# A change to a kernel

A Trainium2 kernel in raw Bass. Each change is traced through the code before it is run; then its result is given, and at the end why.

## The inputs

From the reference program:

~~~python
D_MODEL = 1024
BATCH = 1
SEQ = 512
DEPTH = 1
DEC_BATCH = 8
DEC_SEQ = 1
PAST_LEN = 4096
PAGE_SIZE = 128
N_META = 16
MLA_HEADS = 8
Q_LORA = 384
KV_LORA = 256
NOPE_DIM = 64
ROPE_DIM = 32
V_DIM = 64
ROPE_THETA = 10000.0
Q_BLOCK = 128
RET_HEADS = 4
RET_DK = 128
RET_DV = 128
RET_CHUNK = 128
D_FF = 2816
CONV_W = 3
LN_EPS = 1e-5
RMS_EPS = 1e-6
ALPHA = (2 * DEPTH) ** 0.25
BETA = (8 * DEPTH) ** -0.25
IN_SIZES = (Q_LORA, KV_LORA, ROPE_DIM, RET_HEADS * RET_DK, RET_HEADS * RET_DK, RET_HEADS * RET_DV, RET_HEADS * RET_DV, D_MODEL, D_MODEL)
N_IN = Q_LORA + KV_LORA + ROPE_DIM + 2 * RET_HEADS * RET_DK + 2 * RET_HEADS * RET_DV + 2 * D_MODEL
kernel_name = 'mla_retention_convffn_hybrid_step'
~~~

The reference program's inputs, by name, type and shape:

~~~text
x_prompt: float32 [1, 512, 1024]
x_sample: float32 [8, 1, 1024]
cache_kv_latent: float32 [1, 320, 128, 256]
cache_k_rope: float32 [1, 320, 128, 32]
state_retention: float32 [1, 8, 4, 128, 128]
state_ffn_conv: float32 [1, 8, 2, 2816]
page_table: int32 [8, 32]
meta_tokens: float32 [16, 1024]
ln0_g: float32 [1024]
ln0_b: float32 [1024]
w_in: float32 [1, 1024, 4768]
q_norm_g: float32 [1, 384]
kv_norm_g: float32 [1, 256]
w_uq: float32 [1, 384, 8, 96]
w_uk: float32 [1, 256, 8, 64]
w_uv: float32 [1, 256, 8, 64]
ret_gn_g: float32 [1, 512]
w_attn_out: float32 [1, 512, 1024]
w_ret_out: float32 [1, 512, 1024]
w_o: float32 [1, 1024, 1024]
ln1_g: float32 [1, 1024]
ln1_b: float32 [1, 1024]
w_ffn_in: float32 [1, 1024, 5632]
conv_w: float32 [1, 3, 2816]
conv_b: float32 [1, 2816]
w_ffn_out: float32 [1, 2816, 1024]
ln2_g: float32 [1, 1024]
ln2_b: float32 [1, 1024]
~~~

## The kernel

This version passes the check below. Parts that the changes do not touch are left out, as marked.

~~~python
from contextlib import ExitStack, contextmanager
import numpy as np
import concourse.bass as bass
from concourse import mybir
ALU = mybir.AluOpType
ACT = mybir.ActivationFunctionType
F32 = mybir.dt.float32
F32R = mybir.dt.float32r
I32 = mybir.dt.int32
AX = mybir.AxisListType.X
P = 128
D = 1024
KT = D // P
SEQ, META, DEC = 512, 16, 8
# ... lines 15 to 18 left out
HEADS, NOPE, ROPE, VD = 8, 64, 32, 64
QD_ = NOPE + ROPE
QL, KVL = 384, 256
RH, RD = 4, 128
# ... lines 23 to 26 left out
NCH = 8
# ... lines 28 to 34 left out
SLOT_W = 256
# ... lines 36 to 38 left out
def shape_constants():
# ... lines 40 to 46 left out
    rc, rs = rope_rows(RD // 2)
    mc, ms = rope_rows(ROPE // 2)
    c = {"ret_rope": np.stack([rc, rs], 1), "mla_rope": np.concatenate([mc, ms], 0)}
# ... lines 50 to 76 left out
    for g in range(4):
        for j in range(2 * HEADS):
            m[32 * g + j, 26 + HEADS * g + j % HEADS] = 1.0
    c["small"] = m
    return c
class Count:
    def __init__(self, sem, step=1, start=0):
        self.sem, self.step, self.n, self.term, self.inside = sem, step, start, 0, False
    def add(self, k=1):
        assert not k or not Count.looping or self.inside, f"not declared in the loop: {self.sem}"
        self.n += k
    def after(self, k=1):
        self.add(k)
        assert self.n > 0, f"a wait against zero: {self.sem}"
        return self.term + self.n * self.step
    looping = False
@contextmanager
def loop(eng, count, per):
    with eng.Fori(0, count) as i:
        begun = {}
        for c, k in per.items():
            begun[c], c.term, c.inside = c.n, i * (k * c.step), True
        Count.looping = True
        yield i
        Count.looping = False
        bad = {str(c.sem): (c.n - begun[c], k) for c, k in per.items() if c.n - begun[c] != k}
        assert not bad, f"counts per iteration differ (found, declared): {bad}"
    for c, k in per.items():
        c.n += (count - 1) * k
        c.term, c.inside = 0, False
def build(nc, ins, outs):
    ctx = ExitStack()
    with ctx:
# ... lines 110 to 124 left out
        WH = fixed("w_hi", [P, 2, 8, SLOT_W], F32R)
        WL = fixed("w_lo", [P, 2, 8, SLOT_W], F32R)
# ... lines 127 to 131 left out
        SMALL = fixed("small_consts", [P, 58])
# ... lines 133 to 137 left out
        QS = fixed("q_sample", [P, HEADS, DEC])
# ... lines 139 to 145 left out
        IDX = fixed("page_rows", [P, DEC, NCH + 1], I32)
        IDB = fixed("page_rows_now", [P, 2, NCH + 1], I32)
        CN8 = fixed("latent_new_T", [P, 2, DEC])
# ... lines 149 to 172 left out
        (CTOK, QN, CNT, MR, KRT, KRO, UQ, UK, TQ, QT, KTB, VB, UKT, SG), e2 = plan(
            32768, ("c_tok", [P, NT, KVL]), ("q_lat", [P, 3, COLS]), ("c_lat", [P, 2, COLS]),
            ("mla_rope", [P, COLS]), ("k_rope_T", [P, COLS]), ("k_rope_tok", [P, NT, ROPE]),
            ("w_uq", [P, 3, 2, P]), ("w_uk", [P, 2, P]), ("rope_tmp", [P, 2, COLS]), ("q_heads", [P, 2, COLS]),
            ("k_heads", [P, 2, COLS]), ("v_pair", [P, NT, P]), ("w_uk_T", [P, 2, 2, P]),
            ("gate_out", [P, 2, 2, COLS]))
        (QSQ, RIN), _ = plan(e2, ("lat_sq", [P, 3, COLS]), ("lat_rms", [P, COLS]))
        (EX, SD, PTS), e3 = plan(e2, ("probs", [P, 2, 528]), ("diag", [P, 2, P]), ("probs_T", [P, 2, NT, P]))
        (PGC,), _ = plan(0, ("pages_c", [P, 2, NPAGES, KVL]))
        (CTX, QAB, UV), _ = plan(e3, ("c_tok0", [T0, KVL]), ("q_abs", [P, 2, DEC, HEADS]), ("w_uv", [P, 2, 512]))
        assert PGC.shape[2] * KVL * 4 == 32768
        (PGR, RTT, SCB, PB, PHL, QRB, SSM, OL, SPART, OPART, QB), e4 = plan(
            65536, ("pages_r", [P, 2, NPAGES, ROPE]), ("rope_T", [P, NCH, P]),
            ("scores", [P, 2, 33, HEADS]), ("p_sample", [P, 2, 33, HEADS]), ("p_parts", [P, 32, 2 * HEADS], F32R),
            ("q_rope_blocks", [P, DEC, 4, HEADS]), ("sm", [P, 2, 40]), ("o_lat", [P, 2, HEADS, DEC]),
            ("score_parts", [P, 2, 512]), ("out_parts", [2 * HEADS, KVL]), ("q_parts", [P, 2, 224], F32R))
# ... lines 189 to 194 stand in the diff
            ("attn_lo", [P, 4, COLS], F32R), ("ret_hi", [P, 4, COLS], F32R), ("ret_lo", [P, 4, COLS], F32R),
            ("gates", [P, 2, 2, COLS]))
        YK = at("y_tok", 84000, [P, NT, D])
        assert e5 <= 84000
        XF1 = at("x1_feat", 0, [P, KT, COLS])
        GB1 = at("ln1_gb", 68608, [P, 2, D])
        NH = FFN_TILES[0]
        (FH, FL, AB, ACC, GL, HF), e6 = plan(
            0, ("ffn_hi", [P, NH, COLS], F32R), ("ffn_lo", [P, NH, COLS], F32R), ("a_rows", [P, 2, 2 + META + SEQ]),
            ("conv_acc", [P, 2, COLS]), ("gelu", [P, 2, COLS]), ("h_f32", [P, 2, COLS]))
        (GB2, CST), e7 = plan(e6, ("ln2_gb", [P, 2, D]), ("conv_out", [P, 3, P]))
        assert e7 <= 84000, e7
        assert KT * COLS * 4 == 2 * 4 * COLS * 4
        PS = ctx.enter_context(nc.psum_tensor("PS", [P, 8, 512], F32))
        def pair(p, lo=0, hi=P):
# ... lines 210 to 221 left out
        names = ("consts_landed consts2_landed vectors_T_ready stats_ready std_ready x_normed ln_turned x_hi_ready "
# ... lines 223 to 227 left out
                 "rope_pages0 rope_pages1 rope_turned rope_back chunk_turned ct_act ct_dve chunk_scored q_parts parts_back page_hi page_split p_hi p_split o_parts lat_turned s_full s_bank_free mx_ready mx_turned "
                 "dg_ready mx_spread shifted exp_s sum_ready sum_spread rs_ready pv_chunk pv_full olat_ready a_s_full "
# ... lines 230 to 234 left out
        s_pg = [[sem(f"pages_landed{j}_{c}") for c in range(NCH)] for j in range(2)]
        S = sems
# ... lines 237 to 256 left out
        def evac_cols(t):
            c0, r = tile_cols(t)
            return slice(c0, c0 + r), r
# ... lines 260 to 263 left out
        def _(sp):
# ... lines 265 to 268 left out
            def slot(par, parts, first=False):
                if not first:
                    sp.wait_ge(raw_free.sem, raw_free.after())
                for dst, src in parts:
                    sp.dma_start(dst, src).then_inc(s_win[par], 16)
            def cols_slot(n, w, c0, c1, nk=8, k0=0, first=False):
                par = n % 2
                slot(par, [(RAW[:, par, 0:nk, 0:P], w[:, k0:k0 + nk, bass.ds(c0, P)]),
# ... lines 277 to 298 left out
            sp.dma_start(SMALL[:], consts["small"].ap()).then_inc(c2, 16)
# ... lines 300 to 356 left out
            store(outs[2][0, 0, 0:META, :], CTX[DEC:T0, :])
            store(outs[2][0, 0, META:, :].rearrange("(t p) c -> p t c", p=P), CTOK[:, 1:NT, :])
            store(outs[6][0, :, 0, :], CTX[0:DEC, :])
# ... lines 360 to 428 left out
        def _(pool):
# ... lines 430 to 451 left out
            def chunk(par, c):
                nc.gpsimd.indirect_dma_start(
                    out=PGC[:, par, 4 * c:4 * c + 4, :].rearrange("p r c -> p (r c)"), out_offset=None,
                    in_=lat_rows, in_offset=bass.IndirectOffsetOnAxis(ap=IDB[:, par, c:c + 1], axis=0)
                ).then_inc(s_pg[par][c], 16)
            def rope_page(par):
                nc.gpsimd.indirect_dma_start(
                    out=PGR[:, par, :, :].rearrange("p r c -> p (r c)"), out_offset=None, in_=rope_rows,
                    in_offset=bass.IndirectOffsetOnAxis(ap=IDB[:, par, NCH:NCH + 1], axis=0)
# ... lines 461 to 464 left out
            for c in range(NCH):
# ... lines 466 to 473 left out
            for c in range(NCH):
                chunk(1, c)
            s_full, page_split = Count(S["s_full"]), Count(S["page_split"])
            with loop(pool, 3, {chain: 2, s_full: 2, page_split: 2 * NCH}) as i:
                for par in range(2):
                    pool.wait_ge(s_full.sem, s_full.after())
# ... lines 480 to 482 left out
                    for c in range(NCH):
                        pool.wait_ge(page_split.sem, page_split.after())
# ... lines 485 to 503 left out
        def _(act):
# ... lines 505 to 509 left out
            def hi(n, nk=8, first=False):
# ... lines 511 to 514 left out
                nc.scalar.activation(WH[:, par, 0:nk], RAW[:, par, 0:nk], ACT.Copy).then_inc(s_whi, 1)
            def to_features(dst, g0, b0, early_hi=None):
                for t in range(NT):
# ... lines 518 to 526 left out
                    nc.scalar.activation(XH[:, :, cols], dst[:, :, cols], ACT.Copy).then_inc(S["x_hi_ready"], 1)
# ... lines 528 to 537 left out
            def swap(scale):
                for lo in (0, 64):
                    ins_ = nc.scalar.activation(two(SW[lo:lo + 64, :]), pair(0, 64 - lo, 128 - lo), ACT.Copy,
                                                scale=scale)
                ins_.then_inc(S["swap_ready"], 1)
            def centred():
                act.wait_ge(fa[2].sem, fa[2].after())
                nc.scalar.activation(two(OC[:]), pair(2), ACT.Copy)
# ... lines 546 to 549 left out
            def ret_head(prev, n_next):
                if prev:
                    hi(1)
                act.wait_ge(fa[0].sem, fa[0].after())
                if prev:
# ... lines 555 to 557 left out
                nc.scalar.activation(two(RV[:]), pair(1), ACT.Copy).then_inc(s_free[1], 1)
                if prev:
# ... lines 560 to 563 left out
                if prev:
# ... lines 565 to 567 left out
                if prev:
# ... lines 569 to 584 left out
            nc.scalar.activation(two(QN[:, 0, :]), pair(0), ACT.Copy).then_inc(s_free[0], 1)
            act.wait_ge(done.sem, done.after())
            nc.scalar.activation(two(QN[:, 1, :]), pair(1), ACT.Copy).then_inc(s_free[1], 1)
            act.wait_ge(fa[0].sem, fa[0].after())
            nc.scalar.activation(two(QN[:, 2, :]), pair(0), ACT.Copy).then_inc(chain.sem, 1)
# ... lines 590 to 598 left out
            nc.scalar.activation(two(CNT[:, 0, :]), pair(0), ACT.Copy).then_inc(s_free[0], 1)
            act.wait_ge(done.sem, done.after())
            nc.scalar.activation(two(CNT[:, 1, :]), pair(1), ACT.Copy).then_inc(chain.sem, 1)
# ... lines 602 to 605 left out
            nc.scalar.activation(two(QSQ[:, 2, :]), pair(3), ACT.Sqrt, bias=EPS[:, 1:2], scale=1.0 / KVL
# ... lines 607 to 642 left out
            def probs_back(t):
                act.wait_ge(probs_turned.sem, probs_turned.after())
                r = tile_cols(t)[1]
                if t:
                    k = min(t, 3)
                    nc.scalar.activation(PTS[:, 0, 1:k + 1, :], PS[:, 4, P:(k + 1) * P].rearrange(
                        "p (k c) -> p k c", k=k), ACT.Copy)
                nc.scalar.activation(PTS[0:META, 0, 0, 0:r], PS[0:META, 4, 0:r], ACT.Copy).then_inc(S["pt_act"], 1)
# ... lines 651 to 663 left out
            with loop(act, 4, {landed[0]: 2, landed[1]: 2, reuse: 2, done: 2, gate_full: 6, stored[0]: 1,
                               stored[1]: 1, nmax: NT, probs_turned: NT, turn_free: 4}) as p:
                gate_pair(p)
            for j in range(2):
                act.wait_ge(stored[j].sem, stored[j].after(1))
            hi(N_MERGE + 1, 4)
            ct, scored, shifted = Count(S["chunk_turned"]), Count(S["chunk_scored"]), Count(S["shifted"])
            rope_t, exp_s, pv = Count(S["rope_turned"]), Count(S["exp_s"]), Count(S["pv_chunk"])
            def chunk_hi(c):
                act.wait_ge(ct.sem, ct.after())
                if c >= 2:
                    act.wait_ge(scored.sem, scored.after())
                j = c % 2
                nc.scalar.activation(CTH[:, j].rearrange("p a b -> p (a b)"),
                                     PS[:, 2 * j:2 * j + 2, :].rearrange("p a b -> p (a b)"), ACT.Copy
                                     ).then_inc(S["ct_act"], 1)
# ... lines 680 to 722 stand in the diff
            nc.scalar.activation(BH[:], BT[:], ACT.Copy).then_inc(S["ab_hi"], 1)
            m_added = Count(S["m_added"])
            def merge(jj, nk_next0, nk_next1):
                act.wait_ge(done.sem, done.after())
                hi(N_MERGE + 2, nk_next0)
                act.wait_ge(done.sem, done.after())
                hi(N_MERGE + 3, nk_next1)
                act.wait_ge(m_added.sem, m_added.after())
                nc.scalar.activation(MH[:, bass.ds(jj * 2, 2), :], GG[:, 0], ACT.Copy, scale=0.5
                                     ).then_inc(S["m_hi"], 1)
            with loop(act, 3, {landed[0]: 2, landed[1]: 2, reuse: 2, done: 2, m_added: 1}) as jj:
                merge(jj, 4, 4)
            merge(3, 8, 8)
            def out_pair(jj, more):
                act.wait_ge(fa[0].sem, fa[0].after())
                nc.scalar.activation(two(TT[:, bass.ds(jj * 4, 1), :].rearrange("p a c -> p (a c)")), pair(0),
                                     ACT.Copy).then_inc(s_free[0], 1)
                act.wait_ge(done.sem, done.after())
                nc.scalar.activation(two(TT[:, bass.ds(jj * 4 + 1, 1), :].rearrange("p a c -> p (a c)")), pair(1),
                                     ACT.Copy).then_inc(s_free[1], 1)
                hi(N_O)
                act.wait_ge(fa[2].sem, fa[2].after())
                nc.scalar.activation(two(TT[:, bass.ds(jj * 4 + 2, 1), :].rearrange("p a c -> p (a c)")), pair(2),
                                     ACT.Copy).then_inc(s_free[2], 1)
                act.wait_ge(done.sem, done.after())
                nc.scalar.activation(two(TT[:, bass.ds(jj * 4 + 3, 1), :].rearrange("p a c -> p (a c)")), pair(3),
                                     ACT.Copy).then_inc(s_free[3], 1)
# ... lines 750 to 757 left out
            def conv_start(m, f):
# ... lines 759 to 762 left out
                nc.scalar.activation(AB[:, m, 2:2 + HALF - DEC], PS[:, 2 * m, DEC:HALF], ACT.Copy)
                nc.scalar.activation(AB[:, m, 2 + HALF - DEC:], PS[:, 2 * m + 1, 0:HALF], ACT.Copy).then_inc(chain.sem, 1)
                chain.add()
                nc.scalar.activation(CSP[:, bass.ds(f, 1), :].rearrange("p a c -> p (a c)"),
                                     PS[:, 2 * m + 1, HALF - 2:HALF], ACT.Copy)
                nc.scalar.activation(css(f), PS[:, 2 * m, 0:DEC].rearrange("p (k r) -> p k r", k=2),
                                     ACT.Copy).then_inc(s_free[m], 1)
# ... lines 770 to 775 left out
            for part, nf in enumerate(FFN_TILES):
                f0 = sum(FFN_TILES[:part])
                def ffn_in_pair(i, next_a, next_b):
# ... lines 779 to 784 left out
                    for m in range(2):
                        act.wait_ge(h_ready.sem, h_ready.after())
                        nc.scalar.activation(FH[:, bass.ds(i * 2 + m, 1), :].rearrange("p a c -> p (a c)"), HF[:, m],
                                             ACT.Copy).then_inc(S["h_hi"], 1)
# ... lines 789 to 798 left out
                def out_cols(jj, hi_a, hi_b):
                    act.wait_ge(done.sem, done.after())
                    hi_a()
                    if not last:
                        act.wait_ge(fa[0].sem, fa[0].after())
                        nc.scalar.activation(two(TT[:, bass.ds(jj * 2, 1), :].rearrange("p a c -> p (a c)")), pair(0),
                                             ACT.Copy).then_inc(s_free[0], 1)
                    act.wait_ge(done.sem, done.after())
                    if not last:
                        nc.scalar.activation(two(TT[:, bass.ds(jj * 2 + 1, 1), :].rearrange("p a c -> p (a c)")),
                                             pair(1), ACT.Copy).then_inc(s_free[1], 1)
                    hi_b()
                per = {landed[0]: 2, landed[1]: 2, reuse: 2, done: 2}
                if not last:
                    per[fa[0]] = 1
                with loop(act, 3, per) as jj:
# ... lines 815 to 822 left out
        def _(dve):
# ... lines 824 to 828 left out
            def lo(n, nk=8):
                par = n % 2
                dve.wait_ge(whi.sem, whi.after())
                V.tensor_tensor(WL[:, par, 0:nk], RAW[:, par, 0:nk], WH[:, par, 0:nk].bitcast(F32), ALU.subtract
                                ).then_inc(s_wsplit, 1)
            def norm_tiles(x):
                for t in range(NT):
                    r = tile_cols(t)[1]
                    if x is XK:
# ... lines 838 to 886 left out
            def head_const(h, c0, n):
                return HC[:, bass.ds(h, 1), c0:c0 + n].rearrange("p a c -> p (a c)")
            C_KD, C_KD0, C_G1, C_GP = (2 * P + T0 + j for j in range(4))
            def outputs_back(h):
                dve.wait_ge(fd[3].sem, fd[3].after())
                V.tensor_copy(OT[:, DEC:T0], PS[:, 7, DEC:T0])
                V.tensor_copy(OT[:, T0:], PS[:, 6, :])
                dve.wait_ge(fd[2].sem, fd[2].after())
                dve.wait_ge(state_landed.sem, state_landed.after())
                V.scalar_tensor_tensor(ST[:].rearrange("p (a b) v -> p a (b v)", a=2),
                                       ST[:].rearrange("p (a b) v -> p a (b v)", a=2), head_const(h, C_G1, 1),
                                       PS[:, 4:6, :], ALU.mult, ALU.add).then_inc(S["sn_ready"], 1)
# ... lines 899 to 911 left out
            def ret_head(h, prev):
                if prev:
                    lo(1)
                rotate(RK[:], RD ** -0.5, S["k_feat"])
                if prev:
                    outputs_back(h - 1)
# ... lines 918 to 934 left out
                if prev:
# ... lines 936 to 939 left out
                if prev:
# ... lines 941 to 957 left out
            outputs_back(RH - 1)
            sample_back()
            for c in range(NCH):
                V.tensor_scalar(IDX[:, :, c], PTI[:], 32.0, SMALL[:, 25:26], ALU.mult, ALU.add)
            V.tensor_scalar(IDX[:, :, NCH], PTI[:], 4.0, SMALL[:, 24:25], ALU.mult, ALU.add).then_inc(chain.sem, 1)
            dve.wait_ge(chain.sem, chain.after())
            for c in range(1, NCH):
# ... lines 965 to 1003 left out
            V.tensor_copy(CN8[:], CNT[:, :, 0:DEC]).then_inc(S["lat_normed"], 1)
# ... lines 1005 to 1008 left out
            V.tensor_copy(CTX[:], PS[0:T0, 6, 0:KVL])
# ... lines 1010 to 1014 left out
            def softmax(t):
# ... lines 1016 to 1028 left out
                else:
                    V.tensor_tensor(SD[0:r, :, 0:META], diag[:, :, 0:META],
                                    SMALL[0:r, 0:META].unsqueeze(1).to_broadcast([r, 2, META]), ALU.add).then_inc(chain.sem, 1)
# ... lines 1032 to 1057 left out
            def attn_pair(p):
# ... lines 1059 to 1076 left out
                for ct in range(2):
                    last = V.tensor_copy(QAB[:, ct, :, bass.ds(p * 2, 2)].rearrange("p b h -> p h b"),
                                         PS[:, 6, 16 * ct:16 * ct + 16].rearrange("p (h b) -> p h b", h=2))
# ... lines 1080 to 1106 left out
            ct_a, s_full, page_hi = Count(S["ct_act"]), Count(S["s_full"]), Count(S["page_hi"])
            bank_free, mxt, mxs = Count(S["s_bank_free"]), Count(S["mx_turned"]), Count(S["mx_spread"])
            exp_s, sums, pv_full = Count(S["exp_s"]), Count(S["sum_spread"]), Count(S["pv_full"])
            p_hi, lat_turned = Count(S["p_hi"]), Count(S["lat_turned"])
            def split_query(b):
                q = QAB[:, :, bass.ds(b, 1), :].rearrange("p a b h -> p a (b h)")
                V.tensor_copy(QB[:, :, 96:96 + HEADS], q).then_inc(chain.sem, 1)
                dve.wait_ge(chain.sem, chain.after())
                V.tensor_tensor(QB[:, :, 96 + HEADS:96 + 2 * HEADS], q, QB[:, :, 96:96 + HEADS].bitcast(F32), ALU.subtract
                                ).then_inc(S["q_parts"], 1)
            def chunk_lo(c):
                dve.wait_ge(ct_a.sem, ct_a.after())
                j = c % 2
                V.tensor_tensor(CTL[:, j].rearrange("p a b -> p (a b)"),
                                PS[:, 2 * j:2 * j + 2, :].rearrange("p a b -> p (a b)"),
                                CTH[:, j].rearrange("p a b -> p (a b)").bitcast(F32), ALU.subtract
# ... lines 1123 to 1129 stand in the diff
                V.tensor_tensor(PHL[:, :, HEADS:2 * HEADS], PB[:, par, 0:NPAGES], PHL[:, :, 0:HEADS].bitcast(F32),
                                ALU.subtract).then_inc(S["p_split"], 1)
            def scores_back(par, b):
                dve.wait_ge(s_full.sem, s_full.after())
                V.tensor_copy(SCB[:, par, 0:32, :].rearrange("p k h -> p (k h)"), PS[:, 6, 0:256])
                V.tensor_scalar(SCB[0:DEC, par, 32, :], PS[0:DEC, 6, 256:264], SMALL[0:DEC, bass.ds(b + 16, 1)], None,
                                ALU.add).then_inc(S["s_bank_free"], 1)
                dve.wait_ge(bank_free.sem, bank_free.after())
                V.reduce_max(SSM[:, par, 0:8], SCB[:, par].rearrange("p k h -> p h k"), AX).then_inc(S["mx_ready"], 1)
            def max_rows(par):
                dve.wait_ge(mxt.sem, mxt.after())
                V.reduce_max(SSM[0:8, par, 8:9], PS[0:8, 7, 0:P], AX).then_inc(chain.sem, 1)
                dve.wait_ge(chain.sem, chain.after())
                V.tensor_scalar(SSM[0:8, par, 16:24], IDENT[0:8, 0:8], SSM[0:8, par, 8:9], None, ALU.mult
                                ).then_inc(S["dg_ready"], 1)
            def shift(par):
                dve.wait_ge(mxs.sem, mxs.after())
                V.tensor_tensor(SCB[:, par], SCB[:, par],
                                PS[:, 7, P:P + 8].unsqueeze(1).to_broadcast([P, 33, 8]), ALU.subtract
                                ).then_inc(S["shifted"], 1)
            def sum_rows(par):
                dve.wait_ge(exp_s.sem, exp_s.after())
                V.reduce_sum(SSM[:, par, 24:32], PB[:, par].rearrange("p k h -> p h k"), AX).then_inc(S["sum_ready"], 1)
            def inv_sum(par):
                dve.wait_ge(sums.sem, sums.after())
                V.reciprocal(SSM[:, par, 32:40], PS[:, 7, P + 8:P + 16]).then_inc(S["rs_ready"], 1)
                V.memset(SCB[:, par, 32, :], NEG).then_inc(chain.sem, 1)
                dve.wait_ge(chain.sem, chain.after())
# ... lines 1158 to 1199 stand in the diff
            for hh in range(2):
                last = V.tensor_copy(AT[64 * hh:64 * hh + 64, :, 0:DEC],
                                     PS[64 * hh:64 * hh + 64, 7, 0:64].rearrange("p (a c) -> p a c", a=4)
                                     [:, :, 8 * hh:8 * hh + 8])
            last.then_inc(S["a_done"], 1)
            ab = Count(S["ab_hi"])
            for hi_, lo_, full in ((AH, AL, AT), (BH, BL, BT)):
                dve.wait_ge(ab.sem, ab.after())
                V.tensor_tensor(lo_[:], full[:], hi_[:].bitcast(F32), ALU.subtract).then_inc(S["ab_split"], 1)
            gates, m_hi, m_added = Count(S["gates_back"], 16), Count(S["m_hi"]), Count(S["m_added"])
            done.n = N_MERGE
            def merge(jj, nk):
                dve.wait_ge(gates.sem, gates.after(2))
                dve.wait_ge(fd[0].sem, fd[0].after())
                V.scalar_tensor_tensor(two(GG[:, 0, 0]), two(GG[:, 0, 0]), 1.0, pair(0), ALU.add, ALU.mult
# ... lines 1215 to 1269 left out
            for part, nf in enumerate(FFN_TILES):
# ... lines 1271 to 1309 left out
                per = {whi: 2}
                if last_part:
                    per[fd[0]], per[done] = 1, 2
                with loop(dve, 3, per) as jj:
# ... lines 1314 to 1336 left out
        def _(pe):
# ... lines 1338 to 1340 left out
            def tile(par, m, nk, xh, xl, k0, p, done=None, start=True, stop=True, halves=(0, 1), banks=None):
                for k in range(nk):
                    for w, xs in ((WH, (xh, xl)), (WL, (xh,))):
                        for j, x in enumerate(xs):
                            for half in halves:
                                bank = 2 * p + half
                                last = T.matmul(PS[:, bank, 0:HALF], w[:, par, k, m * P:(m + 1) * P],
                                                x[:, k0 + k, half * HALF:(half + 1) * HALF],
                                                start=start and k == 0 and w is WH and j == 0,
                                                stop=stop and k == nk - 1 and w is WL)
                if done is not None:
# ... lines 1352 to 1428 left out
            def ret_head(prev):
                pe.wait_ge(split.sem, split.after())
                if not prev:
                    pe.wait_ge(free[0].sem, free[0].after())
                tile(0, 0, 8, XH, XL, 0, 0, s_fa[0])
                if prev:
# ... lines 1435 to 1439 left out
                if prev:
# ... lines 1441 to 1445 left out
                if prev:
# ... lines 1447 to 1455 left out
                if prev:
# ... lines 1457 to 1501 left out
            for t in range(1, NT):
                c, _ = evac_cols(t)
                for j in range(2):
                    at_ = (t - 1) % 2 * KVL + j * P
# ... lines 1506 to 1599 left out
                    last = weigh(t)
                last.then_inc(s_fd[1], 1)
                pe.sem_inc(s_free[2], 1)
                pe.sem_inc(s_free[3], 1)
                gate(7)
                pe.wait_ge(attn.sem, attn.after())
            pe.wait_ge(tok_out.sem, tok_out.after())
            pe.sem_inc(s_free[3], 1)
            with loop(pe, 4, {head_w: 7, free[2]: 3, free[3]: 3, split: 2, gate_free[0]: 4, gate_free[1]: 4, uk_T: 1,
                              q_heads: 1, probs: NT, pt_a: NT, pt_d: NT, attn: 1}) as p:
                attn_pair(p)
            pe.wait_ge(free[2].sem, free[2].after())
            pe.wait_ge(free[3].sem, free[3].after())
            pe.wait_ge(gate_free[0].sem, gate_free[0].after())
            pe.wait_ge(gate_free[1].sem, gate_free[1].after())
            pages = [[Count(s_pg[j][c], 16) for c in range(NCH)] for j in range(2)]
# ... lines 1616 to 1622 stand in the diff
                pe.wait_ge(rope_p[par].sem, rope_p[par].after())
                for c in range(NCH):
                    last = T.transpose(PS[:, 2 + c // 4, P * (c % 4):P * (c % 4 + 1)],
                                       PGR[:, par, 4 * c:4 * c + 4, :].rearrange("p r d -> p (r d)"), IDENT)
                last.then_inc(S["rope_turned"], 1)
            def turn_chunk(par, c):
                pe.wait_ge(pages[par][c].sem, pages[par][c].after())
                for ct in range(2):
                    for r in range(4):
                        last = T.transpose(PS[:, 2 * (c % 2) + ct, P * r:P * (r + 1)],
                                           PGC[:, par, 4 * c + r, ct * P:(ct + 1) * P], IDENT)
                last.then_inc(S["chunk_turned"], 1)
            def q_of(b, ct, n=P):
                return QAB[0:n, ct, bass.ds(b, 1), :].rearrange("p b h -> p (b h)")
            def score_chunk(c, b, wait_bank):
                pe.wait_ge(ct_a.sem, ct_a.after())
                pe.wait_ge(ct_d.sem, ct_d.after())
                if c == 0 and wait_bank:
                    pe.wait_ge(bank_free.sem, bank_free.after())
                T.matmul(PS[:, 6, 32 * c:32 * c + 32], RTT[:, c, :],
                         QRB[:, bass.ds(b, 1), :, :].rearrange("p b g h -> p (b g h)"), start=c == 0, stop=False,
                         skip_group_check=True)
                g = c % 4
                for ct in range(2):
                    for x in (CTH, CTL):
                        last = T.matmul(PS[:, 4 + c // 4, :], QB[:, ct, 96 - 32 * g:224 - 32 * g],
# ... lines 1649 to 1667 stand in the diff
            def max_spread(par):
                pe.wait_ge(dg.sem, dg.after())
                T.matmul(PS[:, 7, P:P + 8], ONES[0:8, :], SSM[0:8, par, 16:24], start=True, stop=True
                         ).then_inc(S["mx_spread"], 1)
            def sum_spread(par):
                pe.wait_ge(sums.sem, sums.after())
                T.matmul(PS[:, 7, P + 8:P + 16], ONES, SSM[:, par, 24:32], start=True, stop=True
                         ).then_inc(S["sum_spread"], 1)
# ... lines 1676 to 1736 stand in the diff
                                    OL[:, ct, 2 * p:2 * p + 2, :].rearrange("p h b -> p (h b)"),
                                    start=ct == 0, stop=ct == 1)
            last.then_inc(S["a_s_full"], 1)
            ab, m_added, m_split = Count(S["ab_split"]), Count(S["m_added"]), Count(S["m_split"])
            pe.wait_ge(ab.sem, ab.after(2))
            pe.sem_inc(s_free[0], 1)
            pe.sem_inc(s_free[1], 1)
            pe.sem_inc(s_free[2], 1)
            def merge():
                pe.wait_ge(split.sem, split.after())
                pe.wait_ge(free[0].sem, free[0].after())
                tile(N_MERGE % 2, 0, 4, AH, AL, 0, 0, s_fd[0])
                pe.wait_ge(free[1].sem, free[1].after())
                tile(N_MERGE % 2, 1, 4, AH, AL, 0, 1, s_done)
                pe.wait_ge(split.sem, split.after())
                pe.wait_ge(free[2].sem, free[2].after())
# ... lines 1753 to 1814 left out
_OUTS = [(1, SEQ, D), (DEC, 1, D), (1, 1, SEQ + META, KVL), (1, 1, SEQ + META, ROPE), (1, 1, RH, RD, RD),
         (1, 1, 2, DFF), (1, DEC, 1, KVL), (1, DEC, 1, ROPE), (1, DEC, RH, RD, RD), (1, DEC, 2, DFF)]
# ... lines 1817 to 1832 left out
~~~

## The check

Each version is built for the chip and then run in the instruction-level simulator with its race detector on. The run must end, and the outputs must be finite and agree with the reference within bounds. A version can fail by a data race, a semaphore race, a deadlock, NaN or inf, wrong values, a read of memory that it has not written, or a refusal by the build. The simulator fills memory that was never written with NaN and refuses most reads of bytes that still belong to an earlier tile. The race detector takes semaphore waits and drains, with what follows from them, as order. Queue order serves between TensorE's matmuls and transposes, except in the row-tile case below; on another engine it does not order a compute instruction's write after an earlier compute instruction's read, whatever the distance. It also counts as data races, when nothing orders them, two engines on one PSUM bank and 32-partition quadrant, reads included; two matmuls from different row tiles of one tiling mode into one bank and quadrant; and two Pool instructions in which different Q7 cores both read or both write the same 16 partitions, the cores being counted from each operand's start partition. A wait on an engine's compute instruction covers its earlier compute instructions. Most reads of SBUF or PSUM bytes last written under another tensor's name are refused, padding included.

## Change 1, to the kernel above

~~~diff
--- before.py
+++ after.py
@@ -189,6 +189,8 @@
         CTH, CTL, PGH, PGL = (nc.alloc_sbuf_tensor_at(name, [P, 2, 4, KVL], F32R, offset=base + j * 2 * 4 * KVL * 4)
                               for j, name in enumerate(("pages_T_hi", "pages_T_lo", "pages_hi", "pages_lo")))
         assert 4 * 2 * 4 * KVL * 4 <= 2 * KT * COLS * 4
+        PHI = [PGH[:, 0], PGH[:, 1], WH[:, 0, 4:8, :], WH[:, 1, 4:8, :]]
+        PLO = [PGL[:, 0], PGL[:, 1], WL[:, 0, 4:8, :], WL[:, 1, 4:8, :]]
         assert e4 <= e3
         (MH, ML, AH, AL, BH, BL, GG), e5 = plan(
             0, ("m_hi", [P, KT, COLS], F32R), ("m_lo", [P, KT, COLS], F32R), ("attn_hi", [P, 4, COLS], F32R),
@@ -680,43 +682,58 @@
             def exp_sample(par):
                 act.wait_ge(shifted.sem, shifted.after())
                 nc.scalar.activation(PB[:, par], SCB[:, par], ACT.Exp, scale=SCALE).then_inc(S["exp_s"], 1)
+            def probs_hi(par):
                 act.wait_ge(exp_s.sem, exp_s.after())
                 nc.scalar.activation(PHL[:, :, 0:HEADS], PB[:, par, 0:NPAGES], ACT.Copy).then_inc(S["p_hi"], 1)
             def page_hi(par, c):
-                if c >= 2:
+                if c >= 4:
                     act.wait_ge(pv.sem, pv.after())
-                nc.scalar.activation(PGH[:, c % 2], PGC[:, par, 4 * c:4 * c + 4, :], ACT.Copy
+                nc.scalar.activation(PHI[c % 4], PGC[:, par, 4 * c:4 * c + 4, :], ACT.Copy
                                      ).then_inc(S["page_hi"], 1)
             def parts_back(a):
                 nc.scalar.activation(SPART[:, a, :], PS[:, 4 + a, :], ACT.Copy).then_inc(S["parts_back"], 1)
-            def scores_act(prev):
+            def rope_back():
                 act.wait_ge(rope_t.sem, rope_t.after())
                 nc.scalar.activation(RTT[:].rearrange("p c s -> p (c s)"),
                                      PS[:, 2:4, :].rearrange("p a b -> p (a b)"), ACT.Copy
                                      ).then_inc(S["rope_back"], 1)
-                for c in range(NCH):
+            def sample_act(prev, more=True):
+                for c in range(2, NCH):
                     chunk_hi(c)
-                    if c == 3 and prev is not None:
-                        exp_sample(prev)
+                    if prev is not None:
+                        if c < 6:
+                            page_hi(prev, c - 2)
+                        if c == 6:
+                            exp_sample(prev)
                     if c == 5:
                         parts_back(0)
-                    if c >= 6 and prev is not None:
-                        page_hi(prev, c - 6)
+                if prev is not None:
+                    probs_hi(prev)
                 act.wait_ge(scored.sem, scored.after(2))
                 parts_back(1)
-            def weigh_act(par, c0=2):
-                for c in range(c0, NCH):
-                    page_hi(par, c)
-                act.wait_ge(pv.sem, pv.after(2))
-            scores_act(None)
-            scores_act(0)
-            weigh_act(0)
+                if more:
+                    chunk_hi(0)
+                    rope_back()
+                if prev is not None:
+                    for c in range(4, NCH):
+                        if c == 7 and more:
+                            chunk_hi(1)
+                        page_hi(prev, c)
+                    act.wait_ge(pv.sem, pv.after(4))
+                else:
+                    chunk_hi(1)
+            chunk_hi(0)
+            rope_back()
+            chunk_hi(1)
+            sample_act(None)
             with loop(act, 3, {ct: 2 * NCH, scored: 2 * NCH, shifted: 2, rope_t: 2, exp_s: 2, pv: 2 * NCH}):
                 for par in range(2):
-                    scores_act(1 - par)
-                    weigh_act(1 - par)
+                    sample_act(par)
+            sample_act(0, False)
             exp_sample(1)
-            weigh_act(1, 0)
+            probs_hi(1)
+            for c in range(NCH):
+                page_hi(1, c)
             a_done = Count(S["a_done"])
             act.wait_ge(a_done.sem, a_done.after())
             nc.scalar.activation(AH[:], AT[:], ACT.Copy).then_inc(S["ab_hi"], 1)
@@ -1123,7 +1140,7 @@
                                 ).then_inc(S["ct_dve"], 1)
             def page_lo(par, c):
                 dve.wait_ge(page_hi.sem, page_hi.after())
-                V.tensor_tensor(PGL[:, c % 2], PGC[:, par, 4 * c:4 * c + 4, :], PGH[:, c % 2].bitcast(F32),
+                V.tensor_tensor(PLO[c % 4], PGC[:, par, 4 * c:4 * c + 4, :], PHI[c % 4].bitcast(F32),
                                 ALU.subtract).then_inc(S["page_split"], 1)
             def probs_lo(par):
                 dve.wait_ge(p_hi.sem, p_hi.after())
@@ -1158,42 +1175,53 @@
             def latent_out(par, b):
                 dve.wait_ge(lat_turned.sem, lat_turned.after())
                 V.tensor_tensor(OL[:, :, :, bass.ds(b, 1)].rearrange("p a h b -> p a (h b)"),
-                                PS[:, 7, 256:272].rearrange("p (a h) -> p a h", a=2),
+                                PS[:, 7, 144:160].rearrange("p (a h) -> p a h", a=2),
                                 SSM[:, par, 32:40].unsqueeze(1).to_broadcast([P, 2, 8]), ALU.mult
                                 ).then_inc(S["olat_ready"], 1)
-            def scores_dve(par, b, prev, before=None):
-                split_query(b)
-                for c in range(NCH):
+            def outputs_back():
+                dve.wait_ge(pv_full.sem, pv_full.after())
+                V.tensor_copy(OPART[:], PS[0:2 * HEADS, 7, 256:256 + KVL]).then_inc(S["o_parts"], 1)
+            def sample_dve(par, b, prev, more=True):
+                for c in range(2, NCH):
                     chunk_lo(c)
-                    if c == 0 and before is not None:
-                        latent_out(par, before)
                     if prev is not None:
-                        {1: max_rows, 3: shift, 5: sum_rows, 6: inv_sum}.get(c, lambda q: None)(prev)
-                        if c == 4:
-                            probs_lo(prev)
-                        if c >= 6:
-                            page_lo(prev, c - 6)
+                        if c < 6:
+                            page_lo(prev, c - 2)
+                        {3: max_rows, 5: shift, 7: sum_rows}.get(c, lambda q: None)(prev)
+                if prev is not None:
+                    probs_lo(prev)
+                if more:
+                    chunk_lo(0)
                 scores_back(par, b)
-            def weigh_dve(par, c0=2):
-                for c in range(c0, NCH):
-                    page_lo(par, c)
-                dve.wait_ge(pv_full.sem, pv_full.after())
-                V.tensor_copy(OPART[:], PS[0:2 * HEADS, 4, 0:KVL]).then_inc(S["o_parts"], 1)
-            scores_dve(0, 0, None)
-            scores_dve(1, 1, 0)
-            weigh_dve(0)
+                if more:
+                    split_query(b + 1)
+                if prev is not None:
+                    inv_sum(prev)
+                    for c in range(4, NCH):
+                        if c == 7 and more:
+                            chunk_lo(1)
+                        page_lo(prev, c)
+                    outputs_back()
+                    latent_out(prev, b - 1)
+                else:
+                    chunk_lo(1)
+            split_query(0)
+            chunk_lo(0)
+            chunk_lo(1)
+            sample_dve(0, 0, None)
             with loop(dve, 3, {chain: 6, ct_a: 2 * NCH, page_hi: 2 * NCH, mxt: 2, mxs: 2, exp_s: 2, sums: 2, s_full: 2,
                                bank_free: 2, pv_full: 2, p_hi: 2, lat_turned: 2}) as i:
                 for par in range(2):
-                    scores_dve(par, i * 2 + (2 + par), 1 - par, i * 2 + par)
-                    weigh_dve(1 - par)
-            latent_out(0, DEC - 2)
+                    sample_dve(1 - par, i * 2 + (1 + par), par)
+            sample_dve(1, DEC - 1, 0, False)
             max_rows(1)
             shift(1)
+            sum_rows(1)
             probs_lo(1)
-            sum_rows(1)
             inv_sum(1)
-            weigh_dve(1, 0)
+            for c in range(NCH):
+                page_lo(1, c)
+            outputs_back()
             latent_out(1, DEC - 1)
             a_full = Count(S["a_s_full"])
             dve.wait_ge(a_full.sem, a_full.after())
@@ -1616,7 +1644,7 @@
             rope_p = [Count(S[f"rope_pages{j}"], 16) for j in range(2)]
             ct_a, ct_d, bank_free = Count(S["ct_act"]), Count(S["ct_dve"]), Count(S["s_bank_free"])
             mx, dg, sums, rs = Count(S["mx_ready"]), Count(S["dg_ready"]), Count(S["sum_ready"]), Count(S["rs_ready"])
-            exp_s, olat = Count(S["exp_s"]), Count(S["olat_ready"])
+            olat = Count(S["olat_ready"])
             qrb = Count(S["qrb_ready"])
             pe.wait_ge(qrb.sem, qrb.after())
             def turn_rope(par):
@@ -1649,19 +1677,19 @@
                                         x[:, c % 2].rearrange("p a b -> p (a b)")[:, 512 * ct:512 * ct + 512],
                                         start=g == 0 and ct == 0 and x is CTH, stop=g == 3 and ct == 1 and x is CTL)
                 last.then_inc(S["chunk_scored"], 1)
-            def add_parts():
-                pe.wait_ge(parts.sem, parts.after(2))
-                for a in range(2):
-                    for r in range(4):
-                        out = PS[:, 6, 0:256].rearrange("p (a g r h) -> p a r g h", a=2, g=4, r=4)[:, a, r]
-                        T.matmul(out, SPART[:, a, P * r:P * (r + 1)], SMALL[:, 26:58], start=False,
-                                 stop=a == 1 and r == 3, skip_group_check=True)
+            def add_parts(a):
+                pe.wait_ge(parts.sem, parts.after())
+                for r in range(4):
+                    out = PS[:, 6, 0:256].rearrange("p (a g r h) -> p a r g h", a=2, g=4, r=4)[:, a, r]
+                    last = T.matmul(out, SPART[:, a, P * r:P * (r + 1)], SMALL[:, 26:58], start=False,
+                                    stop=a == 1 and r == 3, skip_group_check=True)
+                return last
             def score_new(b):
                 out = PS[0:DEC, 6, 256:264]
                 for ct in range(2):
                     T.matmul(out, CN8[:, ct, :], q_of(b, ct), start=ct == 0, stop=False)
                 T.matmul(out, KR8[:], QRB[:, bass.ds(b, 1), 0, :].rearrange("p b h -> p (b h)"),
-                         start=False, stop=True).then_inc(S["s_full"], 1)
+                         start=False, stop=True)
             def max_turn(par):
                 pe.wait_ge(mx.sem, mx.after())
                 T.transpose(PS[0:8, 7, 0:P], SSM[:, par, 0:8], IDENT).then_inc(S["mx_turned"], 1)
@@ -1676,61 +1704,74 @@
             def latent_turn():
                 pe.wait_ge(o_parts.sem, o_parts.after())
                 for ct in range(2):
-                    last = T.matmul(PS[:, 7, 256 + 8 * ct:264 + 8 * ct], OPART[:, ct * P:(ct + 1) * P],
+                    last = T.matmul(PS[:, 7, 144 + 8 * ct:152 + 8 * ct], OPART[:, ct * P:(ct + 1) * P],
                                     SMALL[0:2 * HEADS, 26:26 + HEADS], start=True, stop=True)
                 last.then_inc(S["lat_turned"], 1)
-            def sample_scores(par, b, prev, before=False):
-                turn_rope(par)
-                turn_chunk(par, 0)
-                if before:
-                    latent_turn()
+            def sample_weigh(par, midway=None):
+                pe.wait_ge(p_split.sem, p_split.after())
+                pe.wait_ge(rs.sem, rs.after())
+                out = PS[0:2 * HEADS, 7, 256:256 + KVL]
+                for c in range(NCH):
+                    if c == 3 and midway:
+                        midway()
+                    pe.wait_ge(page_split.sem, page_split.after())
+                    for r in range(4):
+                        for x in (PHI, PLO):
+                            last = T.matmul(out, PHL[:, 4 * c + r, :], x[c % 4][:, r, :],
+                                            start=c == 0 and r == 0 and x is PHI, stop=False, skip_group_check=True)
+                    last.then_inc(S["pv_chunk"], 1)
+                T.matmul(PS[0:HEADS, 7, 256:256 + KVL], PB[0:DEC, par, 32, :], CTX[0:DEC, :], start=False, stop=True,
+                         skip_group_check=True).then_inc(S["pv_full"], 1)
+            def second_turn(par):
                 pe.wait_ge(rope_back.sem, rope_back.after())
+                turn_chunk(par, 1)
+            def first_scores(b, wait_bank):
                 pe.wait_ge(q_parts.sem, q_parts.after())
-                for c in range(NCH):
+                score_chunk(0, b, wait_bank)
+            def sample(par, b, prev, more=True):
+                for c in range(1, NCH):
                     if c + 1 < NCH:
                         turn_chunk(par, c + 1)
-                    score_chunk(c, b, prev is not None)
-                    if c == 0 and before:
-                        pe.wait_ge(olat.sem, olat.after())
+                    else:
+                        add_parts(0)
+                    score_chunk(c, b, False)
                     if prev is not None:
-                        {1: max_turn, 3: max_spread, 5: sum_spread}.get(c, lambda q: None)(prev)
-                add_parts()
+                        {2: max_turn, 4: max_spread}.get(c, lambda q: None)(prev)
                 score_new(b)
-            def sample_weigh(par):
-                pe.wait_ge(exp_s.sem, exp_s.after())
-                pe.wait_ge(p_split.sem, p_split.after())
-                pe.wait_ge(rs.sem, rs.after())
-                out = PS[0:2 * HEADS, 4, 0:KVL]
-                for c in range(NCH):
-                    pe.wait_ge(page_split.sem, page_split.after())
-                    for r in range(4):
-                        for x in (PGH, PGL):
-                            last = T.matmul(out, PHL[:, 4 * c + r, :], x[:, c % 2, r, :],
-                                            start=c == 0 and r == 0 and x is PGH, stop=False, skip_group_check=True)
-                    last.then_inc(S["pv_chunk"], 1)
-                T.matmul(PS[0:HEADS, 4, 0:KVL], PB[0:DEC, par, 32, :], CTX[0:DEC, :], start=False, stop=True,
-                         skip_group_check=True).then_inc(S["pv_full"], 1)
+                if more:
+                    turn_chunk(1 - par, 0)
+                    turn_rope(1 - par)
+                add_parts(1).then_inc(S["s_full"], 1)
+                if prev is not None:
+                    sum_spread(prev)
+                    sample_weigh(prev, (lambda: second_turn(1 - par)) if more else None)
+                elif more:
+                    second_turn(1 - par)
+                if more:
+                    first_scores(b + 1, True)
+                if prev is not None:
+                    latent_turn()
             rope_back, q_parts, parts = Count(S["rope_back"]), Count(S["q_parts"]), Count(S["parts_back"])
             o_parts, page_split, p_split = Count(S["o_parts"]), Count(S["page_split"]), Count(S["p_split"])
-            sample_scores(0, 0, None)
-            sample_scores(1, 1, 0)
-            sample_weigh(0)
-            per = {ct_a: 2 * NCH, ct_d: 2 * NCH, bank_free: 2, mx: 2, dg: 2, sums: 2, exp_s: 2, rs: 2, olat: 2,
+            turn_chunk(0, 0)
+            turn_rope(0)
+            second_turn(0)
+            first_scores(0, False)
+            sample(0, 0, None)
+            per = {ct_a: 2 * NCH, ct_d: 2 * NCH, bank_free: 2, mx: 2, dg: 2, sums: 2, rs: 2,
                    rope_p[0]: 1, rope_p[1]: 1, rope_back: 2, q_parts: 2, parts: 4, o_parts: 2, p_split: 2,
                    page_split: 2 * NCH}
             per.update({pages[j][c]: 1 for j in range(2) for c in range(NCH)})
             with loop(pe, 3, per) as i:
                 for par in range(2):
-                    sample_scores(par, i * 2 + (2 + par), 1 - par, True)
-                    sample_weigh(1 - par)
-            latent_turn()
-            pe.wait_ge(olat.sem, olat.after())
+                    sample(1 - par, i * 2 + (1 + par), par)
+            sample(1, DEC - 1, 0, False)
             max_turn(1)
             max_spread(1)
             sum_spread(1)
             sample_weigh(1)
             latent_turn()
-            pe.wait_ge(olat.sem, olat.after())
+            pe.wait_ge(olat.sem, olat.after(DEC))
             for p in range(4):
                 for ct in range(2):
                     last = T.matmul(PS[:, 7, 16 * p:16 * p + 16], UV[:, ct, p * P:(p + 1) * P],
~~~

### Trace

1. Hunks in order.
 - PHI/PLO: four page slots, two in PGH/PGL and two in `WH`/`WL[:, par, 4:8, :]`.
 - ACT: `sample_act` interleaves the probs, page_hi and parts_back steps; chunks 0 and 1 of the next sample come early; `pv` waits start at c = 4.
 - DVE: page_lo uses PLO; latent_out reads bank 7 cols 144:160; outputs_back reads bank 7 cols 256:512; `sample_dve` replaces two functions.
 - PE: `exp_s` wait removed; `add_parts(a)` split; `s_full` moved from score_new to add_parts(1); weigh output moved from bank 4 to bank 7; latent_turn to cols 144:160; new `sample` order; last `olat.after(DEC)`.

2. Do the new slots fit? `WH` is [P, 2, 8, 256] F32R, so `WH[:, 0, 4:8, :]` is [P, 4, 256], equal to `PGH[:, 0]` with KVL = 256. `hi(N_MERGE + 1, 4)` fills only 0:4 of its slot. Names stay w_hi/w_lo for writer and reader. Earlier PE reads of rows 4:8 precede the transposes that ACT awaits through `ct`; DVE follows through `ct_a`. The later `merge(3, 8, 8)` waits on `done`, after all page matmuls in PE order. Fits.

3. Slot reuse. page_hi(4) rewrites slot 0 after pv count 1, page_hi(7) rewrites slot 3 after pv count 4; `pv.after(4)` then brings the sample to 8. Page_hi(0) of the next sample is therefore after pv 7. page_lo waits page_hi, which carries that order to PLO. Count per sample 4 + 4 = 8, per iteration 16 = 2 * NCH.

4. Does the schedule deadlock in the weigh phase? PE does pv 0, 1, 2, then `second_turn`, then pv 3. ACT does page_hi 4, 5, 6 (pv 0, 1, 2), then chunk_hi(1) needs second_turn, then page_hi(7) needs pv 3. second_turn needs rope_back, which ACT did before page_hi(4). DVE mirrors it with chunk_lo(1) at c == 7. Pages for sample b+1 chunk 0 need page_split 0 of sample b-1, issued while b was being scored by `page_lo(prev, c - 2)`. No cycle.

5. Banks 0 to 3. `turn_chunk(1 - par, 0)` writes banks 0, 1 and turn_rope banks 2, 3; chunks 6 and 7 have been read, because score_chunk(6) and (7) waited on ct_a and ct_d. RTT is rewritten after `scored.after(2)`, all eight chunks. second_turn waits for rope_back before banks 2, 3. Ordered.

6. Bank 7: can max_turn hit latent_out's read? mx_ready is posted in scores_back, before latent_out on DVE, so that wait alone does not suffice. But max_turn follows score_chunk(2), whose ct_d is posted by chunk_lo(2), issued on DVE after latent_out; a wait on it covers the earlier instruction. The weigh itself starts after `rs.after()`, hence after the shift and inv_sum reads. Between its first start and `pv_full` only banks 2 and 3 are otherwise written. The removed exp_s wait is replaced by p_split: DVE's probs_lo follows p_hi, which follows ACT's wait on exp_s.

7. Bank 4: parts_back(0) runs after chunk_hi(5), which has taken scored to 4 (chunks 0 to 3). PE then writes bank 5 for chunks 4 to 7. Bank 4 is next written by first_scores, whose ct_a follows both parts_back calls on ACT. QB is rewritten after scores_back has waited for s_full, after score 7. The DVE chain count is split_query 1, max_rows 1, inv_sum 1, times 2 = 6, as declared. `olat.after(DEC)` waits for 8, and eight latent_out calls exist.

8. Bank 6, written-bits. For one sample the order on PE is now:
 - score_chunk(0): rope matmul into cols 0:32, `start=c == 0`, clears the bank's bits on all four quadrants and sets its own.
 - score_chunk(1..6): cols 32c:32c+32, start False, bits clear, so overwrite and set.
 - add_parts(0): cols 0:128, start False, adds onto rope scores.
 - score_chunk(7): cols 224:256.
 - score_new: `out = PS[0:DEC, 6, 256:264]`, `start=ct == 0`.
 - add_parts(1): cols 128:256, all 128 partitions, start False.
 Formerly both halves of add_parts came before score_new.

9. What does score_new's start clear? The Trainium skill's page "PSUM — Partial Sum Buffer" says a first_mm matmul clears the bits over the entire 2 KiB bank on each 32-partition quadrant that it writes, not the data. The output is partitions 0:8, quadrant 0, so the bits of cols 0:256 on partitions 0:31 become clear. The same page says a later matmul without first_mm overwrites where the bit is clear.

10. add_parts(1) then writes. For a = 1, r = 0..3, the four outputs cover cols 128:256 once each. On partitions 0:31 each element is overwritten with the latent score alone; the rope score from RTT/QRB, chunks 4 to 7, is lost. On partitions 32:127 the bits are still set and the sum is right. Could the four r matmuls restore it? No: each names distinct columns, and none carries rope.

11. Could the simulator clear only the named columns, so that nothing is lost? The kernel itself depends on the bank-wide clear: score_chunk(c) for c ≥ 1 uses start False on columns that the previous sample left set, and would otherwise add onto stale scores. The passing result therefore needs the wide clear, and the fault follows from it.

12. Consequence: 4 chunks × 4 page rows × 32 partitions = 512 of 4096 past positions have scores without their rope term, for each of the eight samples, in all heads. Values stay finite: shift uses the maximum of the same faulty scores, and the sum is of positive exponentials. The decode output is a softmax over partly wrong scores. The kernel keeps hi and lo parts for near-fp32 accuracy, which suggests tight bounds. Nothing hangs on these values.

13. Remaining: score_new's cols 256:264 end at its own stop and are not touched by add_parts(1). scores_back waits s_full, now on the last bank 6 matmul, so reading is ordered. score_new lacks `skip_group_check` while the bank's wider accumulation is unfinished; that checker's behaviour is not printed.

14. Weighing: slots, banks and semaphores close; the bit clear between rope scores and add_parts(1) occurs on every schedule, in every sample. The forecast is a run that ends with finite but wrong decode outputs.

Verdict before the run: it gives wrong values (chance of passing: 5 in 100).

### Result

The version failed with a data race.

~~~text
PsumBankConflict: PSUM bank conflict (core 0): DVE READ(PS) and the earlier PE WRITE(PS) both use PSUM bank 7, partitions 0-31, and nothing orders them: the earlier instruction is PE instruction #4008 and engine DVE is only synchronized with PE instructions through #4007.
Prior Instruction I-5896 :  PE Matmult wait:S[mx_ready]>=8 out=[dt.float32@PS_set+3584:[[4096, 8], [1, 128]]] in=[dt.float32@square_consts_57_set:[[640, 128], [1, 128]], dt.float32@sm_131_set+40:[[80, 128], [1, 8]]] start_tensor_calc=True stop_tensor_calc=True is_transpose=True tile_size=(128, 32) tile_position=(0, 0)  update:S[mx_turned]++1
Current Instruction I-2969 : DVE TensorTensor wait:S[lat_turned]>=7 out=[dt.float32@o_lat_132_set+6:[[128, 128], [8, 16]]] in=[dt.float32@PS_set+3728:[[4096, 128], [1, 16]], dt.float32@sm_131_set+32:[[80, 128], [0, 2], [1, 8]]] op=AluOpType.mult  update:S[olat_ready]++1
~~~

## Trying a fix

DVE's latent_out(0, 6), waiting lat_turned >= 7, reads bank 7; PE #4008, max_turn(1) after the last sample, writes partitions 0-7 there on mx_ready >= 8. DVE posts that count in scores_back, before latent_out; its lat_turned wait orders it only through #4007, the last matmul of latent_turn. Within a sample the ct_d wait for chunk 2 closes this, as step 6 says; the tail has no chunk. The change set this off by deferring all olat waits to `olat.after(DEC)`. PE needs seven olat_ready counts before max_turn(1) and the eighth at the end; one wait there leaves the loop alone. Separately, steps 9 and 10 hold: score_new's start clears bits that add_parts(1) needs. score_chunk(0) already cleared cols 256:264, so start=False cures that without reordering.

~~~diff
--- before.py
+++ after.py
@@ -1688,7 +1688,7 @@
                 out = PS[0:DEC, 6, 256:264]
                 for ct in range(2):
-                    T.matmul(out, CN8[:, ct, :], q_of(b, ct), start=ct == 0, stop=False)
+                    T.matmul(out, CN8[:, ct, :], q_of(b, ct), start=False, stop=False, skip_group_check=True)
                 T.matmul(out, KR8[:], QRB[:, bass.ds(b, 1), 0, :].rearrange("p b h -> p (b h)"),
-                         start=False, stop=True)
+                         start=False, stop=True, skip_group_check=True)
             def max_turn(par):
                 pe.wait_ge(mx.sem, mx.after())
@@ -1767,4 +1767,5 @@
                     sample(1 - par, i * 2 + (1 + par), par)
             sample(1, DEC - 1, 0, False)
+            pe.wait_ge(olat.sem, olat.after(DEC - 1))
             max_turn(1)
             max_spread(1)
@@ -1772,5 +1773,5 @@
             sample_weigh(1)
             latent_turn()
-            pe.wait_ge(olat.sem, olat.after(DEC))
+            pe.wait_ge(olat.sem, olat.after())
             for p in range(4):
                 for ct in range(2):
~~~

The wait for seven puts max_turn(1) after latent_out(0, 6), whose lat_turned count PE has already posted, so no cycle arises; the last wait still asks for eight. In score_new the first matmul finds clear bits and overwrites, the next two add, and chunks 4 to 7 keep their rope term. `skip_group_check=True` is the form that score_chunk and add_parts already use for this shared bank. The remaining risk is another race hidden by the first, or a left-out line. Chance of passing: 86 in 100.

The patched version passed the check.

The run confirms that the three hunks together pass; it was in the simulator, not on a chip. The wait for seven cures the race: it orders `max_turn(1)` after `latent_out(0, 6)` and asks for nothing later. Only the tail's overlap of `max_turn(1)` with `latent_out` is given up; the pipelined loop stays. No run tested the `score_new` hunk alone, so its need rests on the written-bits rule. No other printed place needs the same mend.

## Why change 1 failed

The deciding rule is in the check and in the Trainium skill's PSUM page: two engines on one bank and 32-partition quadrant collide even at disjoint columns. Before the change, the tail had `pe.wait_ge(olat.sem, olat.after())` between `latent_turn()` and `max_turn(1)`, and that wait protected the read. A chip would be exposed too, because colliding reads mostly return wrong data with status 1004. Whether the two overlap there was not run.

The trace in hindsight. Step 6 went wrong. It saw that `mx_ready` alone does not suffice, then closed with "max_turn follows score_chunk(2), whose ct_d is posted by chunk_lo(2), issued on DVE after latent_out". That holds inside `sample`, but the tail calls `max_turn(1)` directly, with no later chunk. Step 7 only counted `olat.after(DEC)` to 8 and did not list where the removed `olat` waits had stood. The diff prints the removed wait just above the tail's `max_turn(1)`.

Steps 8 to 12 describe a second fault. By the skill's written-bits rule it stands, and 4 × 4 × 32 = 512 positions is right. The patched version does not have it, having `start=False` in `score_new`. No run shows it alone: the race ended the first run before any comparison, and the patch mended both at once. Step 14's "slots, banks and semaphores close" is false for bank 7 in the tail, and so is its forecast of a run that ends.

To carry over. When software pipelining removes a semaphore wait because a later chunk's wait implies it, check the epilogue separately. There the next PSUM write may follow the last read with no chunk in between, and any two engines on one bank and quadrant need an order.
